# A change to a kernel

A Trainium2 kernel in raw Bass. Each change is traced through the code before it is run; then its result is given, and at the end why.

## The inputs

From the reference program:

~~~python
D_MODEL = 1024
BATCH = 1
SEQ = 512
DEPTH = 2
N_MEM = 256
N_MIXERS = 2
N_A = (DEPTH + 1) // 2
N_B = DEPTH // 2
MIX_WIDTH = D_MODEL
MEM_HEADS = 4
MEM_HEAD_DIM = MIX_WIDTH // 4 // MEM_HEADS
MEM_WIDTH = MEM_HEADS * MEM_HEAD_DIM
MIXER_WIDTH = MIX_WIDTH - MEM_WIDTH
GLA_HEADS = 4
GLA_DV = MIXER_WIDTH // GLA_HEADS
GLA_DK = GLA_DV // 2
GLA_HK = GLA_HEADS * GLA_DK
GLA_GATE_RANK = 16
GLA_GATE_TAU = 16.0
GLA_CHUNK = 64
GLA_IN = 2 * GLA_HK + MIXER_WIDTH + GLA_GATE_RANK + MEM_WIDTH + MIX_WIDTH
DIL_GROUPS = ((128, 1), (512, 4), (2048, 16))
DIL_HEADS = 6
DIL_HEAD_DIM = MIXER_WIDTH // DIL_HEADS
DIL_IN = len(DIL_GROUPS) * 3 * MIXER_WIDTH + MEM_WIDTH + MIX_WIDTH
ROPE_THETA = 500000.0
ROPE_DIM = DIL_HEAD_DIM // 4
NORM_EPS = 1e-6
CTX_LEN = 256
GRID_W = 64
HG_WIDTH = D_MODEL // 2
HG_DIM = 128
HG_HEADS = HG_WIDTH // HG_DIM
CHUNK = 64
DA_WIDTH = D_MODEL // 4
DA_HEADS = 4
DA_V = DA_WIDTH // DA_HEADS
DA_QK = DA_V // 2
Q_BLOCK = 128
FT_GROUPS = 4
def setup_inputs(seed=0):
    out = dict(first_inputs(seed))
    for name, value in second_inputs(seed + 1).items():
        if name != "x":
            out[name + "_2"] = value
    return out
def setup_inputs(seed=0):
    import zlib
    import numpy as np
    out = dict(_drawn_inputs(seed))
    spreads = {}
    factors = {'mem_norm_w': 8.0,
     'norm_w': 2.813,
     'b_gate': 2.694,
     'gla_norm_w': 5.505,
     'norm_g_2': 3.02,
     'hg_lb_logits_2': 8.0,
     'hg_onorm_2': 8.0,
     'da_subln_2': 8.0}
    for name, (base, spread) in spreads.items():
        noise = np.random.default_rng([zlib.crc32(name.encode()), seed]).standard_normal(out[name].shape)
        drawn = base * np.exp(spread * noise) if base else spread * noise
        out[name] = __import__('jax').numpy.asarray(drawn.astype(out[name].dtype))
    for name, factor in factors.items():
        out[name] = (out[name] * factor).astype(out[name].dtype)
    return out
~~~

## The kernel

This version passes the check below. Parts that the changes do not touch are left out, as marked.

~~~python
import math
import itertools
from collections import Counter
from contextlib import ExitStack
import numpy as np
import concourse.bass as bass
from concourse import mybir
F32 = mybir.dt.float32
F32R = mybir.dt.float32r
BF16 = mybir.dt.bfloat16
U16 = mybir.dt.uint16
U32 = mybir.dt.uint32
# ... lines 13 to 40 left out
        lo, hi = CW[name]
# ... lines 42 to 71 left out
        same = (sh // (2 * h)) == (qh // (2 * h))
# ... lines 73 to 97 left out
        self.steps, self.count = [], Counter()
# ... lines 99 to 104 left out
        self.aps, self.until, self.busy, self.i = list(aps), [() for _ in aps], [False] * len(aps), 0
# ... lines 106 to 116 left out
        self.until[j], self.busy[j] = points, False
# ... lines 118 to 150 left out
def together(lead, follow, rate, start=0):
    for _ in range(start):
        next(follow, None)
    due = 0
    for _ in lead:
        due += rate
        while due >= 1:
            due -= 1
            next(follow, None)
    for _ in follow:
        pass
def with_some(lead, other, rate):
    due = 0
    for _ in lead:
        due += rate
        while due >= 1:
            due -= 1
            next(other, None)
        yield
class Chunk:
    def __init__(self, slot, view, ready, until, loads):
        self.slot, self.view, self.ready, self.until, self.loads = slot, view, ready, until, loads
class Proj:
    def __init__(self, out, pairs, need, until, copies, free, beside=None):
        self.beside = beside
        self.out, self.pairs, self.need, self.until, self.copies, self.free = out, pairs, need, until, copies, free
        self.n, self.done = 0, []
class Norm:
    def __init__(self, src, outs, col, g, b, need):
        self.src, self.outs, self.col, self.g, self.b, self.need = src, outs, col, g, b, need
        self.split, self.adds, self.los, self.tmps, self.n = len(outs) == 2, 0, 0, [], 0
        self.banks, self.until, self.hn = (0, 1, 2, 3), (), None
class Head:
    def __init__(self, K, V, nt, q, dirs, v, outs, bufs, pair, turn, out):
# ... lines 185 to 191 stand in the diff
        def sem(name):
            if name not in made:
                made[name] = ctx.enter_context(nc.semaphore("s_" + name))
            return made[name]
        PS = ctx.enter_context(nc.psum_tensor("PS", [128, 8, 512], F32))[:, :, :]
        top = [-(-nc.sbuf_base // 32) * 32]
        def at(name, offset, cols, dt=F32):
# ... lines 199 to 209 left out
        XC = sb("XC", 2048)
# ... lines 211 to 234 left out
        MX = EX[:, 0:2048].rearrange("p (i n) -> p i n", i=2)
        hk = lambda k: HT3[:, k, :]
# ... lines 237 to 242 left out
        def vec(name, at_=0, n=8):
# ... lines 244 to 253 left out
        bank = lambda b: PS[:, b, :]
# ... lines 255 to 261 left out
        wuntil, wloads, wturn = {i: () for i in wslots}, Counter(), [0]
# ... lines 263 to 271 left out
        def load(src, kt, n, slot=None):
            if slot is None:
                slot = wturn[0] % 2
                wturn[0] += 1
            src = src if isinstance(src, list) else [(0, n, src)]
            v = wslots[slot][:, 0:kt * n].rearrange("p (k n) -> p k n", k=kt)
            loads = [(v[:, :, lo:lo + w], a if kt == 0 else a.rearrange("(k p) n -> p k n", p=128)) for lo, w, a in src]
            wloads[slot] += 16 * len(loads)
            c = Chunk(slot, v, (f"w{slot}", wloads[slot]), wuntil[slot], loads)
            P.add("load", c)
            return c
        def load_flat(ap, cols):
            slot = wturn[0] % 2
# ... lines 285 to 289 left out
        def proj(out_, pairs, chunk, need, until, copies, free=(), beside=None, hold=False):
# ... lines 291 to 300 left out
        def count_copies(p):
            for eng, *_ in p.copies:
                count = copies_a if eng == "a" else copies_d
# ... lines 304 to 308 left out
        def proj_now(*a, **kw):
            for p in proj(*a, **kw):
                pass
            return p
        def eng_of(n):
            return "a" if n % 2 else "d"
        def tok(act_k, i, chunk, c0, n, ring, need, dst, eng, scale=None, free=(), K=8):
# ... lines 316 to 320 left out
        def feat(act_k, lo, hi, chunk, c0, m, ring, need, dst, eng, scale=None, free=(), K=8):
# ... lines 322 to 361 left out
        th = norms([Norm(MX[:, i, :], [HT3], 128 * i, vec("mem_norm"), None, [("mem", 16)]) for i in range(2)])
# ... lines 363 to 406 left out
        def gate_job(wcols, ring, need, slots=(None,)):
# ... lines 408 to 422 left out
        def project_out(BRv, nb, tiles, gain, extra, W, copies, finish, need=None, r=None, between=None):
            def turned(i):
                points = []
                for a in range(0, nb, 4):
# ... lines 427 to 437 left out
                    points.append(t.done)
                return points
            src = lambda k: HT3[:, k, :] if k < nb else extra[:, k - nb, :]
            got = turned(tiles[0])
            for i in tiles:
                points, got = got, turned(i + 1) if i + 1 in tiles else None
                ps, bs = [], []
                for c, w in enumerate(W):
                    b = 4 + (2 * i + c) % 4
                    steps = proj(bank(b), [(src(k)[:, 128 * i:128 * i + 128], w.view[:, k, :]) for k in range(8)], w, points,
                                 out_until.get(b, ()), copies(i, c, bank(b)))
                    ps.append(next(steps))
                    if between:
                        between(i, c)
                    for _ in steps:
                        pass
                    out_until[b] = tuple(ps[-1].done)
                    bs.append(b)
                finish(i, ps, bs)
        turn_counts, out_until = Counter(), {}
        def add_x(i, c, bk):
            o = X3[:, i, 512 * c:512 * c + 512]
            return [("d", o, bk, "add")]
        def out_weights(wout):
            return [load(wout[:, 512 * c:512 * c + 512], 8, 512) for c in range(2)]
        def gates_applied(BRv):
            ns = [P.add("ga", BRv[:, i, :], G3[:, i, :]) for i in range(4)]
            return {i: ("ga_d", n) for i, n in enumerate(ns)}
        def modulation(l, half, b, slots, ahead=0, until=(), width=512):
            bk = bank(b)[:, 0:128]
            P.add("mod_0", bk, until)
            count = 6144 // width
            def chunk(c):
                return load(A["w_mod_2"][l][:, width * c:width * c + width], 8, width, slots[c])
            w = chunk(0)
            yield
            for c in range(count):
                n = P.add("mod_m", w, bk, P.count["mod_0"], width)
                wuntil[w.slot] = (("mod_m", n),)
                if ahead <= c < count - 1:
                    w = chunk(c + 1)
                yield
                if width == 256:
                    yield
                P.add("mod_h", half, bk)
                yield
                P.add("mod_t", half, bank(b)[:, 128:256])
                yield
                if width == 256:
                    yield
                P.add("mod_d", l, c, bank(b)[:, 128:256], width)
                yield
                if c < min(ahead, count - 1):
                    w = chunk(c + 1)
                yield
        ar = Arena(at=first_base)
        BR1 = ar.get(4096).rearrange("p (i n) -> p i n", i=4)
        QM1 = ar.get(1024).rearrange("p (f n) -> p f n", f=2)
        qkf = ar.get(8 * 512).rearrange("p (f n) -> p f n", f=8)
        VG = ar.get(4 * 768).rearrange("p (i n) -> p i n", i=4)
        LGA = ar.get(4 * 512).rearrange("p (f n) -> p f n", f=4)
        R64, CAUSAL, MODH = ar.get(512), ar.get(64).bitcast(U32), ar.get(128)
        PBs, PTs = [ar.get(256) for _ in range(4)], [ar.get(256) for _ in range(4)]
# ... lines 501 to 504 left out
        ar.at = at0
        gbufs = [dict(E=ar.get(512), KT=ar.get(384), SP=ar.get(8 * 192), A=ar.get(256)) for _ in range(2)]
        n = P.count["fence"]
# ... lines 508 to 510 left out
        mods = modulation(0, MODH, 7, [1, 0, 1, 0] + [1] * 8, 4)
        th = norms([Norm(X3[:, i, :], [HT3], 128 * i, vec("norm"), None, [("x", 16)]) for i in range(4)])
        r = banks(0, 1, 2, 3, 4, 5, 6)
        for b_ in range(4):
            r.until[b_] = (("norm_m", 2 * P.count["norm2"]),)
        wa = A["w_in_a"][0]
        for j in range(2):
            w = load(wa[:, 384 * j:384 * j + 384], 8, 384, j)
            next(mods)
            for h in range(4):
                feat(hk, 0, 512, w, 96 * h, 96, r, th, qkf[0:96, 4 * j + h, :], eng_of(h), 96.0 ** -0.5 if j == 0 else None)
                if h:
                    next(mods)
            next(mods)
        w = load(wa[:, 1536:1808], 8, 272, 0)
        next(mods)
# ... lines 527 to 548 left out
        def gla_head(h, sring, tring, pring, oring):
# ... lines 550 to 574 left out
            for cs in ((0, 1, 2, 3), (4, 5, 6)):
                take = [pring.take() for _ in range(2)]
                at_ = {c: take[c % 2][1][0:96, 192 * (c // 2 % 2):192 * (c // 2 % 2) + 192] for c in cs}
# ... lines 578 to 600 left out
        for _ in with_some(with_some(rounds(lanes), gates, 0.55), mods, 1.2):
            pass
        for _ in itertools.chain(gates, mods):
# ... lines 604 to 609 left out
        def then_normed(i, ps, bs):
            v = Norm(X3[:, i, :], [HT3], 128 * i, vec("norm", 8), None, [*ps[0].done, *ps[1].done, gated[3]])
            v.banks = (2, 3)
            ths.append(v)
# ... lines 614 to 620 left out
        def rec_bufs(K, V, nt, nd, mask, early, late, products, weights, decays):
            TT = 128 * nt
            def own(get):
                return dict(SP=[Ring(get(nt * V)) for _ in range(nd)], QH=[Ring(get(TT)) for _ in range(nd)], DEC=[Ring(decays.pop()) for _ in range(nd)])
            both = dict(KH=Ring(early(TT)), KT=[Ring(early(K * nt)) for _ in range(nd)], mask_need=mask)
            first = own(early)
            both.update(X=Ring(*[late(7 * 256) for _ in range(3)]), M=Ring(*[late(1024) for _ in range(2)], *products), A=Ring(*weights))
            second = own(late)
            both.update(mask=[late(256) for _ in range(nd)])
            return [dict(both, **first), dict(both, **second)]
        def prepare(H, before=None):
            K, V, nt, b = H.K, H.V, H.nt, H.b
            while not H.gneed:
                yield
            for d, (k, lg, rev, order) in enumerate(H.dirs):
# ... lines 636 to 638 left out
                jt, kt, kt_until = b["KT"][d].take()
                js, sp, sp_until = b["SP"][d].take()
                jq, qh, qh_until = b["QH"][d].take()
                jd, dec, dec_until = b["DEC"][d].take()
                H.kt[d], H.dec[d] = kt, dec
                H.state[d] = dict(sp=sp[0:K, 0:nt * V].rearrange("p (i n) -> p i n", n=V), until=sp_until, at={})
                H.slots[d] = (jt, js, jq, jd)
                n = P.add("hp1", H, d, kh[0:K, 0:H.nt * 128], kh_until, dec, dec_until, qh[0:K, 0:nt * 128], qh_until)
                H.cum[d] = ("hp_c", n)
                yield
                yield
                n = P.add("hp2", H, d, kh[0:K, 0:128 * nt], qh[0:K, 0:128 * nt])
                H.q_ready[d] = (qh, ("hp_p", n))
                yield
                got = []
                for a in range(0, nt, 4):
                    e = min(nt, a + 4)
                    while H.turn.full():
                        yield
                    j, bk, until = H.turn.take()
                    m = P.add("hp3", H, d, a, e, kh, kt, bk, until, kt_until, ("hp_m", n))
                    H.turn.done(j, ("hp_v", m))
                    got.append(("hp_v", m))
# ... lines 662 to 664 left out
                H.steps += [(a, d) for a in range(nt - 1)]
            H.steps.sort()
            per = 512 // V
            for g0 in range(0, len(H.steps), per):
                some = H.steps[g0:g0 + per]
                while H.turn.full():
                    yield
                j, bk, until = H.turn.take()
                n = P.add("hp4", H, some, bk, until)
                yield
                yield
                yield
                for s_, (a, d) in enumerate(some):
                    order = H.dirs[d][3]
                    m = P.add("hp5", H, a, d, bk[0:K, V * s_:V * s_ + V], n)
                    H.state[d]["at"][order[a + 1]] = ("hp_u", m)
                    H.state[d]["last"] = ("hp_u", m)
                    b["KT"][d].done(H.slots[d][0], ("hp_g", n))
                    b["DEC"][d].done(H.slots[d][3], ("hp_u", m))
                H.turn.done(j, ("hp_u", m))
            if before:
                while not before.begun:
                    yield
                H.units = units(H)
                for u in range(2):
                    while H.b["X"].full():
# ... lines 691 to 693 left out
                while not before.multiplied or H.pair.full():
# ... lines 695 to 705 left out
        def levels_begin(H, u):
# ... lines 707 to 710 left out
            H.begun = u + 1 == len(H.units)
# ... lines 712 to 715 left out
        def levels_multiply(H, u):
            i, d = H.units[u]
            L = H.lv[u]
# ... lines 719 to 723 left out
        def levels_reduce(H, u):
            i, d = H.units[u]
            L = H.lv[u]
            jm, M, m_until = H.b["M"].take()
# ... lines 728 to 746 left out
        def recur(H, ended):
# ... lines 748 to 770 left out
            def last():
# ... lines 772 to 778 left out
        def pieces_of(a, *widths):
            at_ = [sum(widths[:j]) for j in range(len(widths) + 1)]
# ... lines 781 to 792 left out
        th = ths[3]
# ... lines 794 to 799 left out
        oring.until[0] = out_until[7]
# ... lines 801 to 803 left out
        def head_project(h):
            QK, V_ = qkT[h % 2], VV[h % 2]
            done, late = [], None
            free = qk_until[h % 2]
# ... lines 808 to 897 left out
        tring.until[1], oring.until[0] = r.until
# ... lines 899 to 913 left out
        P.add("ld", "fw", FW, A["final_norm_w"].rearrange("(o n) -> o n", o=1).broadcast_to([128, 1024]), P.count["fence"], ())
# ... lines 915 to 917 left out
        def final_normed(i, ps, bs):
# ... lines 919 to 921 left out
            ths.append(v)
# ... lines 923 to 930 left out
        def residual_rows(GV, cl, dgs, l, j, gc, ring):
            for who in range(2):
                n = P.add("rr_c", cl[:, 8 * who:8 * who + 8], modcol(l, j, who), gc)
                for half in range(2):
                    m = P.add("rg", cl[:, 8 * who + 4 * half:8 * who + 4 * half + 4], dgs[half], n)
                yield
                for half in range(2):
                    j_, bk, until = ring.take()
                    eng = eng_of(half)
                    P.add("rr", GV[:, who, 512 * half:512 * half + 512], dgs[half], m - 1 + half, bk, until, eng)
                    rr_counts[eng] += 1
                    ring.done(j_, ("rr_" + eng, rr_counts[eng]))
            yield
        rr_counts = Counter()
        def add_normed(y, i, GV, need, junk):
# ... lines 946 to 953 stand in the diff
            def product(a):
                P.add("df_o", a)
                if a.h == 3:
                    P.add("df_q", a, SQ)
            jobs = []
            for i in tiles:
                for h in range(4):
# ... lines 961 to 970 left out
                    jobs.append(a)
            for at_ in range(len(jobs) + 2):
                if at_ < len(jobs):
                    P.add("df_s", jobs[at_])
                    P.add("df_x", jobs[at_])
                fill(jobs[min(at_, len(jobs) - 1)].i)
                if at_ >= 2:
                    product(jobs[at_ - 2])
                    fill(jobs[at_ - 2].i)
                if 1 <= at_ <= len(jobs):
                    P.add("df_t", jobs[at_ - 1])
                if at_ < len(jobs):
                    P.add("df_w", jobs[at_])
                if at_ >= 3 and jobs[at_ - 3].h == 3:
# ... lines 985 to 987 left out
        for l in range(2):
            both = l == 0
            nt = 6 if both else 4
# ... lines 991 to 1033 left out
            th = [*ths[5], *ths[order[-1]]]
# ... lines 1035 to 1042 left out
            for who, (n, name, tiles0, off) in enumerate(((T, "k_dft", 0, 0), (TC, "k_dftc", 4, 512))):
                if who and not both:
                    continue
                kt = n // 128
# ... lines 1047 to 1063 left out
            n, ar.at = P.count["fence"], base
            sets = []
            for b_ in range(2):
                def get(n, b_=b_):
                    if b_:
                        return X[:, 768 * n:768 * n + 768] if n < 5 else XC[:, 768 * (n - 5):768 * (n - 4)]
                    return EX[:, 768 * n:768 * n + 768] if n < 5 else ar.get(768)
                t6 = [get(n) for n in range(7)]
                sets.append((t6[0], t6[1:3], t6[3:5], t6[5].rearrange("p (i n) -> p i n", i=6), t6[6].rearrange("p (i n) -> p i n", i=6)))
            w1, third = wslots[1], ar.get(768)
            sets.append((w1[:, 0:768], [w1[:, 768 * j:768 * j + 768] for j in (1, 2)], [w1[:, 768 * j:768 * j + 768] for j in (3, 4)],
                         third.rearrange("p (i n) -> p i n", i=6), BR[:, :, 384:512]))
            set_until = [(), (("spill", spilled[0]),), ()]
# ... lines 1077 to 1079 left out
            hb = rec_bufs(128, 128, 6, 2, ("mask", 32 * (l + 1)), early.get, late, [HNB],
                          [X[:, 3840:3968], X[:, 3968:4096], XC[:, 1664:1792], XC[:, 1792:1920]], [XC[:, 1920 + 8 * j:1928 + 8 * j] for j in range(4)])
            for b_ in hb:
                for ring in b_["DEC"]:
                    ring.until[0] = set_until[1]
            SQ = AR[:, early.at - 256:early.at]
            prr, early_w = banks(6, 7), {}
            hpair, hturn, hout = Ring(pair(0), pair(2)), banks(4, 6) if both else banks(4, 6, 7), banks(5)
            heads = []
            for h in range(4):
                QF, KF, LG, VH, GH = sets[h % 3]
                H = Head(128, 128, 6, QF, [(KF[0], LG[0], 0, [4, 5, 0, 1, 2, 3]), (KF[1], LG[1], 1, [5, 4, 3, 2, 1, 0])],
                         [VH[:, i, :] for i in range(6)], list(range(nt)), hb[h % 2], hpair, hturn if h else prr, hout)
                H.to = [BR[:, i, 128 * h:128 * h + 128] for i in range(nt)]
                H.gate = [GH[:, i, :] for i in range(nt)]
# ... lines 1095 to 1103 stand in the diff
                    while len(ws) <= min(n, 4):
                        ws.append(load(pieces(h)[len(ws)], 8, 128, slots(h)[len(ws)]))
                    return ws[n] if n < 5 else None
                if slots is None:
                    w = load([(128 * j, 128, a) for j, a in enumerate(pieces(h)[:3])], 8, 384)
                    ws += [Chunk(w.slot, w.view[:, :, 128 * j:128 * j + 128], w.ready, w.until, ()) for j in range(3)]
                else:
                    weights(1)
                if not both:
                    P.add("qzero", QF[:, 512:768], free)
                qn, owed = 768 if both else 512, []
                def settle():
                    if owed:
                        j, p, got = owed.pop()
                        proj_copies(p)
                        prr.done(j, *p.done)
                        got += p.done
                def one(n, lo, last, o, got):
                    if prr.full():
                        settle()
                    while prr.full():
                        yield
                    j, bk, until = prr.take()
                    bk = bk[:, 0:256]
                    w = weights(n)
                    p = proj_now(bk, [(w.view[:, k, :], hk(k)[:, lo:lo + 256]) for k in range(8)], w, th, until,
                                 [("a", o[:, lo:lo + 256], bk, None)], free, hold=True)
                    settle()
                    owed.append((j, p, got))
                    if slots and last:
# ... lines 1134 to 1141 left out
                for d in range(2):
                    P.add("hg", LG[d], KF[d], zs[d][-1], free)
                nq = P.add("hq", QF[:, 0:qn], qs[-1])
                ng = P.count["hg"]
                if slots is None:
                    w = load([(128 * j, 128, a) for j, a in enumerate(pieces(h)[3:])], 8, 256)
                    ws += [Chunk(w.slot, w.view[:, :, 128 * j:128 * j + 128], w.ready, w.until, ()) for j in range(2)]
                yield
                for i in range(6):
# ... lines 1151 to 1153 left out
                    if i == 4:
                        for d in range(2):
                            P.add("hl", LG[d], ng - 1 + d)
                        H.need += [("hl", P.count["hl"]), ("hg_k", ng), ("hq", nq)] + ([] if both else [("qzero", P.count["qzero"])])
                    if prr.full():
                        settle()
                    while prr.full():
                        yield
                    j, bk, until = prr.take()
# ... lines 1163 to 1169 stand in the diff
                        p = proj_now(bk[:, 0:128], x(v), v, th, until, [cv], free, hold=True)
                    settle()
                    owed.append((j, p, vs))
                    yield
                settle()
                if h == 2:
                    early_w[h + 1] = load(pieces(h + 1)[0], 8, 128, slots(h + 1)[0])
                H.vneed += [vs[-1]]
                yield
                P.add("hv", GH[:, 0:nt, :], vs[-1])
# ... lines 1180 to 1185 stand in the diff
            def third_set(set_until=set_until):
# ... lines 1187 to 1193 stand in the diff
                while due[0] >= 1:
                    due[0] -= 1
                    next(filling, None)
            attention_stage(l, [4, 5, 0, 1, 2, 3] if both else [0, 1, 2, 3], QKT, DV, BR, PAs, PTds, SQ, fill)
            for _ in filling:
                pass
            fence()
            for d in range(2):
# ... lines 1202 to 1211 stand in the diff
            join_slot()
            wuntil[1] = set_until[2]
            W = out_weights(A["w_out_2"][l])
            fence()
            n = P.count["fence"]
            P.add("ld", "spill", X, XSP[:, 0:4096], n, (("spill", spilled[0]),))
            spilled[0] += 16
            if both:
                P.add("ld", "spill", XC, XSP[:, 4096:6144], n, ())
                spilled[0] += 16
            xneed = [("spill", spilled[0])]
            TT = 128 * nt
# ... lines 1224 to 1228 left out
            Yf = AR[:, 0:nt * 1024].rearrange("p (i n) -> p i n", i=nt)
# ... lines 1230 to 1237 left out
            rows = itertools.chain(residual_rows(GV, CL[2], DGs, l, 2, gc(1), tr), residual_rows(GF, CL[3], DGs, l, 5, gc(3), tr))
# ... lines 1239 to 1242 left out
            def after_y(i, ps, bs, GV=GV, rows=rows, xneed=xneed, SQs=SQs, TMs=TMs, items=items, hn=hn, tmps=tmps, HH=HH, cols=cols, cneed=cneed, l=l):
                next(rows, None)
                gneed = [("rr_a", rr_counts["a"]), ("rr_d", rr_counts["d"])]
# ... lines 1246 to 1256 left out
            th = norm_end(items[-1])
# ... lines 1258 to 1330 left out
            at_ = 2
# ... lines 1332 to 1390 left out
        def pe_program(e):
            mm = lambda o, l, r, start, stop: e.o.matmul(o, l, r, start=start, stop=stop, skip_group_check=True)
# ... lines 1393 to 1406 left out
            def norm2(n, v):
                for hf in range(2):
# ... lines 1409 to 1413 left out
                    turn(bank(v.banks[(u - 1) % len(v.banks)]), [hn[:, 128 * (4 * hf + k):128 * (4 * hf + k + 1)] for k in range(4)]).then_inc(sem("norm_t"))
            def pj0(n, p):
                e.wait_all(p.need)
                e.wait_all(p.until)
                half = len(p.pairs) // 2
                for k in range(half):
                    mm(p.out, *p.pairs[k], k == 0, False)
            def pj1(n, p):
                half = len(p.pairs) // 2
# ... lines 1423 to 1426 left out
            def ma_s(n, m):
                e.wait_all(m.s_until)
                mm(m.s[:, 0:256], m.q, m.k, True, True).then_inc(sem("ma_s"))
# ... lines 1430 to 1451 left out
            def mod_t(n, half, t):
                e.wait_ge("mod_h", n)
                e.o.transpose(t, half, ident).then_inc(sem("mod_t"))
            def gl(n, h, bk, until, ready):
# ... lines 1456 to 1458 left out
                mm(bk, WGU[0:16, 96 * h:96 * h + 96], GL[0:16, :], True, True).then_inc(sem("gl_p"))
            def hp3(n, H, d, a, b, kh, kt, bk, until, kt_until, ready):
# ... lines 1461 to 1463 left out
            def hp4(n, H, some, bk, until):
                e.wait_all(H.vneed)
                e.wait_all(until)
                for j, (a, d) in enumerate(some):
                    i = H.dirs[d][3][a]
                    e.wait_ge(*H.state[d]["kt_ready"])
                    m = mm(bk[0:H.K, H.V * j:H.V * j + H.V], H.kt[d][:, H.K * i:H.K * i + H.K], H.v[i], True, True)
                m.then_inc(sem("hp_g"))
            def hl3(n, H, i, d, L, until):
                k, rev = H.dirs[d][0], H.dirs[d][2]
                x3 = L["xb"][0:H.K, :].rearrange("p (l n) -> p l n", l=7)
                e.wait_all(L["weighed"])
                e.wait_all(until)
                for t in range(2):
                    for l in range(1, 7):
                        for hf in range(2):
                            x = x3[:, l, 128 * t + 64 * hf:128 * t + 64 * hf + 64]
                            mm(L["S"][64 * hf:64 * hf + 64, t, 64 * (l - 1):64 * l], x, x, True, True)
# ... lines 1482 to 1488 stand in the diff
                o = lambda t, lo, hi: bk[lo:hi, H.V * t:H.V * t + H.V]
                for *_, ready in H.am[i]:
                    e.wait_ge(*ready)
                for t in range(2):
                    for d, (_, M, _, Am, _) in enumerate(H.am[i]):
                        for lo in (0, 64):
                            mm(o(t, lo, lo + 64), Am[lo:lo + 64, 64 * t:64 * t + 64], H.v[i + t][lo:lo + 64, :], t + d == 0, False)
                for t in range(2):
                    for d in range(len(H.dirs)):
                        if i + t in H.state[d]["at"]:
                            e.wait_ge(*H.state[d]["at"][i + t])
                            e.wait_ge(*H.q_ready[d][1])
                            mm(o(t, 0, 128), H.q_ready[d][0][0:H.K, 128 * (i + t):128 * (i + t) + 128], H.state[d]["sp"][:, i + t, :], False, False)
# ... lines 1502 to 1508 stand in the diff
                e.wait_all(until)
                turn(bk, [g.lg[:, 128 * i:128 * i + 128] for i in range(4)]).then_inc(sem("g_t"))
            def g4(n, g, bk, until):
                e.wait_ge("g_q", n)
                e.wait_ge("g_k", n)
                e.wait_all(until)
                for i in range(4):
                    for hf in range(2):
                        c = slice(128 * i + 64 * hf, 128 * i + 64 * hf + 64)
                        m = mm(bk[64 * hf:64 * hf + 64, 64 * i:64 * i + 64], g.k[:, c], g.q[:, c], True, True)
                m.then_inc(sem("g_s"))
            def g5(n, g, to, until, u):
                e.wait_ge(*g.turned)
                e.wait_all(until)
                for c, o in to.items():
                    lo = 64 * (c % 2)
                    m = mm(o, g.KT[lo:lo + 64, 96 * (c // 2):96 * (c // 2) + 96], g.v[c], True, True)
                m.then_inc(sem("g_p"))
            def g6(n, g, i, bk, until):
# ... lines 1528 to 1531 left out
                for t in range(2):
                    for lo in (0, 64):
                        mm(o(t, lo), g.A[lo:lo + 64, i + t, :], g.v[2 * (i + t) + lo // 64], t == 0, False)
                for t in range(2):
                    for lo in (0, 64):
                        c = 2 * (i + t) + lo // 64
                        if c:
                            m = mm(o(t, lo), g.q[:, 64 * c:64 * c + 64], g.SP[:, c, :], False, True)
# ... lines 1540 to 1558 left out
            def rr(n, gv, dg, g, bk, until, eng):
                e.wait_ge("rr_g", g)
                e.wait_all(until)
                mm(bk, ones, dg, True, True).then_inc(sem("rr_p"))
# ... lines 1563 to 1604 left out
        def act_program(e):
            def rstd(st, n, count, name, v):
                e.wait_ge(name, v)
                e.activation(st[:, n:2 * n], st[:, 0:n], ACT.Ln, scale=1.0 / count, bias=eps).then_inc(sem(name))
# ... lines 1609 to 1629 left out
            def norm2(n, v):
                if v.split:
                    for hf in range(2):
                        e.wait_ge("norm_b", v.adds - 1 + hf)
                        e.wait_ge("norm_l", v.los - 2 + hf - 1)
                        hi = v.outs[0][:, 4 * hf:4 * hf + 4, v.col:v.col + 128]
                        e.activation(hi, k3(v.tmps[hf]), ACT.Copy).then_inc(sem("norm_h"))
# ... lines 1637 to 1639 left out
            def pjc(n, p):
                for eng, to, bk, scale in p.copies:
                    if eng == "a":
                        e.wait_ge("pj", p.n)
                        e.wait_all(p.free)
                        e.activation(to, bk, ACT.Copy, scale=1.0 if scale is None else scale).then_inc(sem("pj_a"))
# ... lines 1646 to 1667 left out
            def hp1(n, H, d, kh, kh_until, dec, dec_until, qh, qh_until):
                k, lg, rev, order = H.dirs[d]
# ... lines 1670 to 1675 left out
                e.activation(dec[0:H.K, 0:H.nt], end.rearrange("p i o -> p (i o)"), ACT.Exp).then_inc(sem("hp_d"))
                e.wait_all(qh_until)
                e.activation(qh, lg, ACT.Exp).then_inc(sem("hp_x"))
            def hp3(n, H, d, a, b, kh, kt, bk, until, kt_until, ready):
                K = H.K
# ... lines 1681 to 1716 left out
            def qturn(n, ins, tb, until, ready, to, eng, free):
                if eng == "a":
                    e.wait_ge("qturn_p", n)
                    e.wait_all(free)
# ... lines 1721 to 1771 left out
            def hg(n, lg, kf, ready, free):
                e.wait_ge(*ready)
                e.wait_all(free)
# ... lines 1775 to 1785 left out
            def cv(n, o, src, ready, until):
# ... lines 1787 to 1795 left out
            def gt_end(n, late, a_until):
                hi, lo, v, m, _ = late
# ... lines 1798 to 1803 left out
        def dve_program(e):
# ... lines 1805 to 1855 left out
            def norm2(n, v):
                for hf in range(2):
# ... lines 1858 to 1862 left out
                    if v.split:
                        e.wait_ge("norm_h", v.los - 2 + hf - 1)
                        e.wait_ge("norm_l", v.los - 2 + hf - 1)
# ... lines 1866 to 1870 left out
                if v.split:
                    for hf in range(2):
                        ks = slice(4 * hf, 4 * hf + 4)
                        hi, lo = (o[:, ks, v.col:v.col + 128] for o in v.outs)
                        e.wait_ge("norm_h", v.los - 1 + hf)
                        tt(lo, k3(v.tmps[hf]), hi.bitcast(F32), ALU.subtract).then_inc(sem("norm_l"))
# ... lines 1877 to 1879 left out
            def pjc(n, p):
                for eng, to, bk, scale in p.copies:
                    if eng == "d":
                        e.wait_ge("pj", p.n)
                        e.wait_all(p.free)
# ... lines 1885 to 1922 left out
            def mod_h(n, half, bk):
                e.wait_ge("mod_m", n)
                e.wait_ge("mod_t", n - 1)
                copy(half, bk).then_inc(sem("mod_h"))
# ... lines 1927 to 1946 left out
            def hp1(n, H, d, kh, kh_until, dec, dec_until, qh, qh_until):
                k, lg, rev, order = H.dirs[d]
                K, nt = H.K, H.nt
# ... lines 1950 to 1953 left out
                e.o.tensor_tensor_scan(o_, con("reset")[0:K, 0:128 * nt], o_, 0.0, ALU.mult, ALU.add).then_inc(sem("hp_c"))
                e.wait_ge("hp_c", n)
                e.wait_all(kh_until)
                tt(kh.rearrange("p (i n) -> p i n", n=128), end.broadcast_to([K, nt, 128]), b3, ALU.subtract).then_inc(sem("hp_s"))
# ... lines 1958 to 1960 left out
            def hp5(n, H, a, d, r, g):
# ... lines 1962 to 1967 left out
                else:
                    e.wait_ge(*H.state[d]["at"][i])
                    e.wait_ge("hp_d", DEC_N[id(H), d])
                    stt(s3[:, nx, :], s3[:, i, :], H.dec[d][0:H.K, i:i + 1], r, ALU.mult, ALU.add).then_inc(sem("hp_u"))
            def hl1(n, H, i, d, xb, until):
                k, lg, rev, order = H.dirs[d]
                K = H.K
                x3 = xb[0:K, :].rearrange("p (l n) -> p l n", l=7)
                lo, hi = 128 * i, 128 * i + 256
                e.wait_ge(*H.cum[d])
# ... lines 1978 to 1985 left out
            def hl2(n, H, i, d, L):
                k, lg, rev, order = H.dirs[d]
                x3 = L["xb"][0:H.K, :].rearrange("p (l n) -> p l n", l=7)
                e.wait_ge(*L["exped"])
# ... lines 1990 to 1993 left out
            def hl4(n, H, d, L, M, m_until, Am, a_until):
                rev = H.dirs[d][2]
                mk = H.b["mask"][rev].bitcast(BF16).unsqueeze(1).broadcast_to([128, 2, 512])
                e.wait_ge(*H.b["mask_need"])
                e.wait_ge(*L["multiplied"])
                e.wait_all(m_until)
                tt(M.rearrange("p (t n) -> p t n", t=2), L["S"], mk, ALU.mult).then_inc(sem("hl_z"))
# ... lines 2001 to 2004 left out
            def hoe(n, H, i, bk, o):
                st = stat(12, 8, o)
                e.wait_ge("ho_a", 3 * o)
                e.wait_ge(*H.gneed)
# ... lines 2009 to 2063 left out
            def qturn(n, ins, tb, until, ready, to, eng, free):
                if eng == "d":
                    e.wait_ge("qturn_p", n)
                    e.wait_all(free)
# ... lines 2068 to 2161 left out
            def qzero(n, q, free):
                e.wait_all(free)
# ... lines 2164 to 2171 left out
            def cv(n, o, src, ready, until):
# ... lines 2173 to 2180 left out
            def gt_end(n, late, a_until):
                hi, lo, v, m, _ = late
# ... lines 2183 to 2195 left out
        def pool_program(e):
# ... lines 2197 to 2203 left out
            def hl1(n, H, i, d, xb, until):
                k, lg, rev, order = H.dirs[d]
                K = H.K
                x3 = xb[0:K, :].rearrange("p (l n) -> p l n", l=7)
                lo, hi = 128 * i, 128 * i + 256
                e.wait_ge(*H.cum[d])
# ... lines 2210 to 2217 left out
            def hl2(n, H, i, d, L):
                k, lg, rev, order = H.dirs[d]
                x3 = L["xb"][0:H.K, :].rearrange("p (l n) -> p l n", l=7)
                e.wait_ge(*L["exped"])
# ... lines 2222 to 2232 left out
        def sp_program(e):
# ... lines 2234 to 2239 left out
            def load(n, c):
                e.wait_all(c.until)
                for to, src in c.loads:
                    e.o.dma_start(to, src).then_inc(sem(c.ready[0]), 16)
# ... lines 2244 to 2253 left out
            def stored(n):
                e.wait_ge("out", 64)
                e.wait_ge("dump", 16 * P.count["dump"])
# ... lines 2257 to 2282 left out
        for engine, wrap, program in ((nc.tensor, Queue, pe_program), (nc.scalar, ActQueue, act_program),
                                      (nc.vector, Queue, dve_program), (nc.gpsimd, Queue, pool_program), (nc.sync, Queue, sp_program)):
# ... lines 2285 to 2297 left out
    arrays, A = {}, {}
# ... lines 2299 to 2301 left out
        A[name] = nc.dram_tensor(f"in_{name}", a.shape, _mybir.dt.from_np(a.dtype), kind="ExternalInput").ap()
    for name, a in zip(("k_const", "k_dft", "k_dftc", "k_mask", "k_gla"), shape_tables()):
        arrays[name] = a
        A[name] = nc.dram_tensor(name, a.shape, _mybir.dt.from_np(a.dtype), kind="ExternalInput").ap()
# ... lines 2306 to 2309 left out
~~~

## The check

Each version is built for the chip and then run in the instruction-level simulator with its race detector on. The run must end, and the outputs must be finite and agree with the reference within bounds. A version can fail by a data race, a semaphore race, a deadlock, NaN or inf, wrong values, a read of memory that it has not written, or a refusal by the build. The simulator fills memory that was never written with NaN and refuses most reads of bytes that still belong to an earlier tile. The race detector takes semaphore waits and drains, with what follows from them, as order. Queue order serves between TensorE's matmuls and transposes, except in the row-tile case below; on another engine it does not order a compute instruction's write after an earlier compute instruction's read, whatever the distance. It also counts as data races, when nothing orders them, two engines on one PSUM bank and 32-partition quadrant, reads included; two matmuls from different row tiles of one tiling mode into one bank and quadrant; and two Pool instructions in which different Q7 cores both read or both write the same 16 partitions, the cores being counted from each operand's start partition. A wait on an engine's compute instruction covers its earlier compute instructions. Most reads of SBUF or PSUM bytes last written under another tensor's name are refused, padding included.

## Change 1, to the kernel above

~~~diff
--- before.py
+++ after.py
@@ -185,7 +185,7 @@
         self.K, self.V, self.nt, self.q, self.dirs, self.v, self.outs, self.b = K, V, nt, q, dirs, v, outs, bufs
         self.pair, self.turn, self.out, self.need, self.vneed = pair, turn, out, [], []
         self.state, self.q_ready, self.steps, self.lv, self.am, self.slots = {}, {}, [], {}, {}, {}
-        self.cum, self.kt, self.dec, self.begun, self.multiplied, self.gneed = {}, {}, {}, False, False, None
+        self.cum, self.kt, self.dec, self.begun, self.multiplied, self.ended, self.gneed = {}, {}, {}, False, False, False, None
 def build(nc, A, out, dump=None):
     with ExitStack() as ctx:
         made = {}
@@ -946,8 +946,8 @@
             return "an_x", P.add("an", y, xt(i), GV[:, 0 if i < 4 else 1, :], need, junk)
         arp = con("arope").rearrange("p (c i a n) -> p c i a n", c=2, i=4, a=2)
         cs64 = con("cs64")
-        RATE, FILL, MODS = ((1.2, 1.2, 1.6, 1), (1.4, 1.4, 2, 1)), ((0.8, 1.3), (0, 1.75)), (1.2, 1.2, 1.2, 1.2)
-        LAST = 0.6, 0.8
+        RATE, FILL, MODS = ((1, 2, 2, 1), (1.4, 2.5, 2.5, 1)), ((0.5, 0.85), (0, 1.1)), (1.7, 1.7, 1.7, 1.7)
+        FLOW = 0.64, 0.93
         xneed = [("xc", 16)]
         spilled = [0]
         def attention_stage(l, tiles, QKT, DV, BR, PAs, PTds, SQ, fill):
@@ -1095,9 +1095,11 @@
                 heads.append(H)
             def pieces(h, w2=w2):
                 return [w2[:, c + 128 * h:c + 128 * h + 128] for c in (1536, 2048, 0, 512, 1024)]
-            def project(h, prr=prr, slots=None, both=both, l=l, sets=sets, heads=heads, th=th, set_until=set_until):
+            def project(h, prr=prr, slots=None, after=None, both=both, l=l, sets=sets, heads=heads, th=th, set_until=set_until):
                 QF, KF, LG, VH, GH = sets[h % 3]
                 H = heads[h]
+                while after and not after.ended:
+                    yield
                 free = set_until[h % 3]
                 ws = [early_w[h]] if h in early_w else []
                 def weights(n):
@@ -1163,7 +1165,10 @@
                     v, g = weights(3), weights(4)
                     x = lambda w, i=i: [(hk(k)[:, 128 * i:128 * i + 128], w.view[:, k, :]) for k in range(8)]
                     cv, cg = (("a", o[:, i, :], bk[:, 128 * a:128 * a + 128], None) for a, o in enumerate((VH, GH)))
-                    if i < nt:
+                    if i < nt and slots is None:
+                        p = proj_now(bk[:, 0:256], [(hk(k)[:, 128 * i:128 * i + 128], w.view[:, k, :]) for k in range(8)], v, th, until, [cv, cg], free,
+                                     hold=True)
+                    elif i < nt:
                         p = proj_now(bk[:, 0:128], x(v) + x(g), v, [g.ready, *th], until, [cv, cg], free, bk[:, 128:256], hold=True)
                         wuntil[g.slot] = wuntil[v.slot]
                     else:
@@ -1180,6 +1185,7 @@
                 H.gneed = ("hv", P.count["hv"])
             def main(h, heads=heads, set_until=set_until):
                 def ended():
+                    heads[h].ended = True
                     set_until[h % 3] = (("hoe", P.count["hoe"]), ("ho", P.count["ho"]), ("hl_p", heads[h].weighed), ("hl_q", heads[h].weighed))
                 yield from recur(heads[h], ended)
             by_quarter = lambda h: [quarters[(5 * h + j) % 2] for j in range(5)]
@@ -1187,7 +1193,7 @@
                 split_slot()
                 set_until[2] = wuntil[1]
                 yield
-            filling = itertools.chain(project(0), prepare(heads[0]), project(1), third_set(), project(2, slots=by_quarter))
+            filling = itertools.chain(project(0), prepare(heads[0]), project(1), third_set())
             due = [0]
             def fill(i, filling=filling, due=due, l=l):
                 due[0] += FILL[l][i < 4]
@@ -1202,10 +1208,11 @@
                 P.add("ld", "mask", hb[0]["mask"][d].bitcast(U16), A["k_mask"][:, 512 * d:512 * d + 512], P.count["fence"], ())
             levels_first(heads[0])
             preps = [prepare(heads[h + 1], heads[h]) for h in range(3)] + [iter(())]
-            last = project(3, prr=hturn, slots=by_quarter)
+            early_w[2] = load(pieces(2)[0], 8, 128, by_quarter(2)[0])
+            flow = itertools.chain(*[project(h, prr=hturn, slots=by_quarter, after=heads[0] if h == 3 else None) for h in (2, 3)])
             mods = modulation(1, XC[:, 1536:1664], 7, ["q2"] * 24, 24, width=256) if both else iter(())
             for h in range(4):
-                together(with_some(with_some(main(h), mods, MODS[h]), last if h else iter(()), LAST[l]), preps[h], RATE[l][h], 1)
+                together(with_some(with_some(main(h), mods, MODS[h]), flow, FLOW[l]), preps[h], RATE[l][h], 1)
             carried_end()
             for _ in mods:
                 pass
@@ -1482,7 +1489,8 @@
                     for hf in range(2):
                         c = slice(128 * (i + t) + 64 * hf, 128 * (i + t) + 64 * hf + 64)
                         mm(L["S"][64 * hf:64 * hf + 64, t, 384:448], k[:, c], H.q[:, c], True, True)
-                    m = mm(L["S"][:, t, 448:512], x3[:, 0, 128 * t:128 * t + 128], x3[:, 0, 128 * t + 64 * (not rev):128 * t + 64 * (not rev) + 64], True, True)
+                    at_ = lambda hf: x3[:, 0, 128 * t + 64 * hf:128 * t + 64 * hf + 64]
+                    m = mm(L["S"][64 * rev:64 * rev + 64, t, 448:512], at_(rev), at_(1 - rev), True, True)
                 m.then_inc(sem("hl_m"))
             def ho(n, H, i, bk, until):
                 e.wait_all(until)
@@ -1502,7 +1510,7 @@
                 for t in range(2):
                     for d, (_, M, _, Am, _) in enumerate(H.am[i]):
                         lo = 64 * H.dirs[d][2]
-                        m = mm(o(t, 64 - lo, 128 - lo), M[:, 512 * t + 448:512 * t + 512], H.v[i + t], False, True)
+                        m = mm(o(t, 64 - lo, 128 - lo), M[lo:lo + 64, 512 * t + 448:512 * t + 512], H.v[i + t][lo:lo + 64, :], False, True)
                 m.then_inc(sem("ho"))
             def g3(n, g, bk, until):
                 e.wait_ge("g_o", n)
~~~

### Trace

1. The diff in order.
- `Head` gains `ended = False`.
- `RATE`, `FILL` and `MODS` change, and `LAST` becomes `FLOW`. These set how builder generators interleave.
- `project` gains `after`, and yields until `after.ended`.
- With `slots is None` and `i < nt`, v and g become one matmul chain into `bk[:, 0:256]`.
- `main`'s `ended()` sets the flag.
- `project(2)` leaves `filling`. It runs in `flow` on `hturn`, with its first weight put in `early_w[2]`.
- `hl3` writes only rows `64*rev:64*rev+64` of S columns 448:512.
- `ho` contracts the cross term over 64 partitions instead of 128.

2. Does the joined projection use the right weights? For `slots is None`, the last assignment before the loop is `w = load([... pieces(h)[3:]], 8, 256)`, and `ws` then holds five chunks. `weights(3)` and `weights(4)` load nothing. `w.view[:, k, :]` is [128, 256], with v in 0:128 and g in 128:256. The output is `bk[:, 0:256]` in 8 pairs. The copies read `bk[:, 128 * a:128 * a + 128]` for a = 0 (VH) and a = 1 (GH), so the columns agree. v and g share `w.ready`, so dropping `g.ready` loses no wait. `pj0` takes half = 4 with k = 0 starting, and the other four pairs follow in `pj1`. The path without `beside` already serves the `else` branch. 256 fp32 columns fit one bank. The inner lambda's `w` is its own parameter.

3. Are the rows in `hl3` right? For rev = 0, t = 0 the output is S[0:64, 0, 448:512], stationary `at_(0)` (columns 0:64), moving `at_(1)` (64:128). Before, the moving operand was `64 * (not rev)` = 64, and rows 0:64 came from stationary columns 0:64. For rev = 1 the output is S[64:128], stationary 64:128, moving 0:64. Kept values are identical. K is 128 (all rows of the array), so no row tiles arise here.

4. What is in the rows not written? `hl4` still reads all of `L["S"]` as [128, 2, 512]. For rev = 0, rows 64:128 of 448:512 are stale. Pairs 0 and 2 are banks 0 to 3. `norm2` turned four 128-column blocks into banks (0,1,2,3), so every partition and column was written under the one name PS. The stale values are finite products. The DVE waits on `L["multiplied"]`, and that wait covers TensorE's earlier writes. So no never-written read arises.

5. Who reads those rows of M afterwards? In `ho` the cross term reads `M[lo:lo+64, ...]`, where lo = 64 * rev: 0:64 for rev 0 and 64:128 for rev 1. These are exactly the fresh rows. The reduction into Am is left out; Am serves only products inside a 64-block, while 448:512 is the cross block that `ho` adds separately. No stale value is seen to reach an output.

6. Is the shorter contraction right? Output rows are `64 - lo : 128 - lo`. For rev 0 keys 0:64 go to query rows 64:128; for rev 1 the reverse. Both operands start at partition lo. The old other half of M stood for masked keys, so the sum is unchanged.

7. Does `ho` now collide across row tiles? Am matmuls use row tile 0 into rows 0:64 and row tile 64 into rows 64:128. The new cross matmuls use row tile 0 into 64:128 and row tile 64 into 0:64 of the same bank, so across the two groups one quadrant meets two row tiles. Between them stand K = 128 matmuls `mm(o(t, 0, 128), H.q_ready[d][0][0:H.K, ...], ...)`.
Are they always there? Orders are [4,5,0,1,2,3] and [5,4,3,2,1,0]. Tile 4 lacks state only in d = 0 and tile 5 only in d = 1; other tiles have both. Each call has at least one for each t. Such a matmul occupies every row group and writes all four quadrants, and is in another tiling mode. The Trainium skill's TensorE page says matmuls start and end in program order, while its PSUM page warns of different row tiles in one bank. The full-array matmul orders against both sides by queue order. The remaining risk is a detector that compares the two 64-row groups without taking the step between.

8. Inside the last loop, d = 0 is tile 0 into quadrants 2,3 and d = 1 is tile 64 into 0,1; t = 1 repeats the same pairing. No quadrant gets two row tiles. The next `ho` on bank 5 starts after `e.wait_all(until)`. Only the first Am matmuls have start set, so `has_written` bits survive until the final accumulation.

9. `hturn` now serves `project(2)` during `main(0)`. For l = 0 it is banks 4 and 6; modulation has 7. `prr` also had bank 6, but its users finish before `fence()`. At a yield, `project` owes one slot at most, since `settle()` precedes `owed.append`. `prepare` holds one at most and takes only when it holds none. Two slots suffice, and `if prr.full(): settle()` frees the project's own.

10. Is the third set still ready? `third_set` is now last in `filling`, and sets `set_until[2] = wuntil[1]` before the fence. `project(2)` reads `free` on its first step, later. `early_w[2]` is loaded into `quarters[0]`, after `split_slot`. `weights(1)` then takes `quarters[1]`, index 2 takes `quarters[0]` again, each with its own `wuntil`. For h = 3 the early load goes to `quarters[15 % 2]` = `quarters[1]`, as its first step expects.

11. Can `project(3)` overwrite set 0 early? It waits for `ended`, and `free = set_until[0]` is read after that loop. `ended()` sets the flag and the tuple with no yield between. The tuple names the counts of `hoe`, `ho`, `hl_p`, `hl_q`.

12. Can the build loop for ever? `prepare(heads[2])` yields until `gneed`, and `for _ in follow` no longer advances `flow`. So `project(2)` must end within the leads of heads 0 and 1, and `project(3)` within those of 0 to 2. A project is about 17 or 18 steps from the printed yields, so 36 steps at 0.64 need about 56 lead steps over three heads, 19 a head; for l = 1 at 0.93, about 13 a head. `recur` is left out. With 6 and 4 units per head, each with several stages, these counts look reachable, though not proved.

13. Nothing printed fails. The riskiest new access is the 64-row cross matmul in `ho`; the full-array `mm(o(t, 0, 128), ...)` between the groups closes it. Second is the flow rate of step 12. The forecast is a pass, with a data race as the main alternative.

Verdict before the run: it passes the check (chance of passing: 73 in 100).

### Result

The version failed with a data race.

~~~text
PsumBankConflict: PSUM bank conflict (core 0): PE WRITE(PS) and the earlier PE WRITE(PS) both use PSUM bank 5, partitions 64-95, and nothing orders them: the earlier instruction is PE instruction #3495 and engine PE is only synchronized with PE instructions through #3425. PSUM collision: two Tensor Engine matmuls from different row tiles (stationary operands at SBUF partitions 64 and 0, tiling mode 64x64) write the same PSUM bank quadrant (partitions 64-127 and 64-127) without ordering. The PE array runs different row tiles of one tiling mode concurrently; on trn2 this is NRT error 1004 (PSUM_COLLISION) at 4 or more fp32 columns per matmul and silently wrong sums at 1-2 columns.
Prior Instruction I-4405 :  PE Matmult out=[dt.float32@PS_set+264832:[[4096, 64], [1, 128]]] in=[dt.float32@AR_61_set+1607168:[[25014, 64], [1, 128]], dt.float32@X_55_set+266176:[[4096, 64], [1, 64]]] start_tensor_calc=False stop_tensor_calc=False tile_size=(64, 64) tile_position=(64, 64) 
Current Instruction I-4412 :  PE Matmult out=[dt.float32@PS_set+264704:[[4096, 64], [1, 128]]] in=[dt.float32@AR_61_set+6144:[[25014, 64], [1, 128]], dt.float32@AR_61_set+14272:[[25014, 64], [1, 64]]] start_tensor_calc=False stop_tensor_calc=True tile_size=(64, 64) tile_position=(0, 64) 
~~~

## Trying a fix

Step 7 names this pair: the row-64 `Am` write for t = 1 (264832) and row-0 cross write for t = 0 (264704), both on bank 5, partitions 64-127. The full-array matmul leaves PE synchronized only through #3425. A wait on the last `Am` matmul must precede the cross group.

~~~diff
--- before.py
+++ after.py
@@ -1501,5 +1501,6 @@
                     for d, (_, M, _, Am, _) in enumerate(H.am[i]):
                         for lo in (0, 64):
-                            mm(o(t, lo, lo + 64), Am[lo:lo + 64, 64 * t:64 * t + 64], H.v[i + t][lo:lo + 64, :], t + d == 0, False)
+                            m = mm(o(t, lo, lo + 64), Am[lo:lo + 64, 64 * t:64 * t + 64], H.v[i + t][lo:lo + 64, :], t + d == 0, False)
+                m.then_inc(sem("ho_row"))
                 for t in range(2):
                     for d in range(len(H.dirs)):
@@ -1508,4 +1509,5 @@
                             e.wait_ge(*H.q_ready[d][1])
                             mm(o(t, 0, 128), H.q_ready[d][0][0:H.K, 128 * (i + t):128 * (i + t) + 128], H.state[d]["sp"][:, i + t, :], False, False)
+                e.wait_ge("ho_row", n)
                 for t in range(2):
                     for d, (_, M, _, Am, _) in enumerate(H.am[i]):
~~~

Each `ho` call raises `ho_row` once, on its last `Am` matmul, and waits for `n` before the cross group, so the wait covers every earlier 64-row write. The increment precedes the wait on the same queue, so no deadlock follows. The risks are one more semaphore, `n` likely counting from 1 as for `mod_h`, and a fault in the later `flow` schedule that this race hid. A pass is likelier. Chance of passing: 80 in 100.

The patched version passed the check.

The run confirms that a wait on the last `Am` product orders the cross group; it was not run on a chip. The patch cures the fault and keeps both narrowed products. It gives up any overlap of `Am` and cross products. "must precede the cross group" is too strong: the 128-row contraction needed no such wait. That `n` counts from 1 rested on left-out lines. `hl3` needs no mending, as its cross product contracts 128 rows.

## Why change 1 failed

The check's stated rule decides the case: queue order serves between TensorE's matmuls and transposes except between two matmuls from different row tiles of one tiling mode into one bank and quadrant, and the order it takes there comes from waits and drains, with what follows from them. The full-array products between the groups are therefore not credited as order. Before the change the cross product contracted 128 rows, so it was no 64-row tile and queue order covered it. The Trainium skill's PSUM page makes simultaneous writes of this kind a real collision. Harm on a chip is possible here, not shown: no run settles whether the two can overlap across a full-array matmul.

The trace in hindsight. Step 7 went wrong. It found the meeting of two row tiles in one quadrant, then closed it with "The full-array matmul orders against both sides by queue order". That transitive order was assumed. The printed `ho` had no wait on TensorE's own earlier products between the groups; its waits there are on `at` ("hp_u") and `q_ready` ("hp_p"). The in-order start and end cited from the TensorE page does not exclude overlap either, since that page shows row tiles running concurrently. The patched version adds the missing wait and passes.

Step 8 compared only the cross matmuls with each other, so its "No quadrant gets two row tiles" holds within that loop alone. Step 13 repeated the false closure, though step 7 had named the exact detector risk. Step 5's account of Am rests on lines not printed, and step 12's rate estimate stayed unproved; the passing run shows neither to be at fault.

To carry over. When a matmul's contraction is cut so that it uses only a row tile of the array, here 64 rows, list the row tile and output quadrant of every matmul of the same tiling mode that writes the same PSUM bank. Leave out those covered by a wait or drain that TensorE has since passed. A wait on another engine counts only as far as it implies that those matmuls have ended. Do not count a full-array matmul in between as order for this check.
